# A change to a kernel

A Trainium2 kernel in raw Bass. Each change is traced through the code before it is run; then its result is given, and at the end why.

## The inputs

From the reference program:

~~~python
D_MODEL = 1024
BATCH = 1
SEQ = 512
DEPTH = 2
N_HEADS = 16
N_KV_HEADS = 2
HEAD_DIM = 64
GROUP = N_HEADS // N_KV_HEADS
ROT_DIM = HEAD_DIM // 4
ROPE_THETA = 500000.0
WINDOW = 128
BLOCK = 128
CONV_CH = D_MODEL // 2
CONV_WIDTH = 31
D_FF = -(-(8 * D_MODEL) // (3 * 256)) * 256
EPS = 1e-6
Q_W = N_HEADS * HEAD_DIM
KV_W = N_KV_HEADS * HEAD_DIM
IN_W = Q_W + 2 * KV_W + 2 * CONV_CH + 2 * D_MODEL
SPLITS = tuple(int(s) for s in np.cumsum([Q_W, KV_W, KV_W, CONV_CH, CONV_CH, D_MODEL])[:])
DEPTH_2 = 1
EXPAND = 2
D_MIX = EXPAND * D_MODEL
D_SSD = D_MIX // 2
D_SB = D_MIX - D_SSD
N_SSD_HEADS = D_SSD // HEAD_DIM
N_SB_HEADS = D_SB // HEAD_DIM
SSD_GROUPS = 2
SSD_STATE = 128
CONV_WIDTH_2 = 4
D_CONV = D_SSD + 2 * SSD_GROUPS * SSD_STATE
SSD_CHUNK = 128
SB_BLOCK = 128
D_FF_2 = -(-8 * D_MODEL // (3 * 256)) * 256
N_MOD = 6
IN_SPLITS = [int(s) for s in np.cumsum([D_SSD, D_CONV, N_SSD_HEADS, D_SB, D_SB])]
D_IN_PROJ = IN_SPLITS[-1] + D_SB
def setup_inputs(seed=0):
    out = dict(first_inputs(seed))
    for name, value in second_inputs(seed + 1).items():
        if name != "x":
            out[name + "_2"] = value
    return out
def setup_inputs(seed=0):
    import zlib
    import numpy as np
    out = dict(_drawn_inputs(seed))
    spreads = {}
    factors = {'norm_mix': 4.391,
     'q_norm': 8.0,
     'k_norm': 8.0,
     'sinks': 8.0,
     'conv_b': 2.93,
     'conv_ln_g': 5.027,
     'conv_ln_b': 5.571,
     'norm_ffn': 2.827,
     'b_ada_2': 5.878,
     'norm1_w_2': 8.0,
     'conv_b_2': 64.0,
     'd_skip_2': 200.0,
     'ssd_norm_w_2': 173.07,
     'q_norm_w_2': 80.627,
     'k_norm_w_2': 86.918,
     'norm2_w_2': 22.727}
    for name, (base, spread) in spreads.items():
        noise = np.random.default_rng([zlib.crc32(name.encode()), seed]).standard_normal(out[name].shape)
        drawn = base * np.exp(spread * noise) if base else spread * noise
        out[name] = __import__('jax').numpy.asarray(drawn.astype(out[name].dtype))
    for name, factor in factors.items():
        out[name] = (out[name] * factor).astype(out[name].dtype)
    return out
~~~

## The kernel

This version passes the check below. Parts that the changes do not touch are left out, as marked.

~~~python
import concourse.bass as bass
from concourse import mybir
from contextlib import ExitStack
F32, F32R, BF16, I32 = mybir.dt.float32, mybir.dt.float32r, mybir.dt.bfloat16, mybir.dt.int32
ACT, ALU = mybir.ActivationFunctionType, mybir.AluOpType
AX = mybir.AxisListType
P, T, D = 128, 512, 1024
KT = D // P
BLK = T // P
DEPTH = 2
HD, NH = 64, 16
FT = 22
# ... lines 13 to 22 left out
    at, out = 0, {}
# ... lines 24 to 27 left out
LAYER_PARAMS, LAYER_COLS = columns([("norm_mix", KT), ("norm_ffn", KT), ("qk_gain", 9), ("sink", NH),
# ... lines 29 to 34 left out
CONSTS, N_CONSTS = columns([("ident", P), ("ones", P), ("halves", 64), ("later", P), ("keep", P), ("swap", P),
                            ("cos", T), ("sin", T)])
def build(nc, x_t, stream, ada, params, consts, masks, out_t):
    ctx = ExitStack()
    with ctx:
        def sb(name, shape, dt=F32, on=ctx):
            return on.enter_context(nc.sbuf_tensor(name, shape, dt))
        def stage(name):
            return ctx.enter_context(nc.semaphore(name))
# ... lines 44 to 56 left out
        win_mask, diag_mask = sb("win_mask", [P, 2 * 2 * P], BF16), sb("diag_mask", [P, P], BF16)
        ident_bf = sb("ident_bf", [P, P], BF16)
# ... lines 59 to 64 left out
        neg_sink = sb("neg_sink", [P, NH])
        row_max, neg_max, sink_arg = sb("row_max", [P, 2, 4]), sb("neg_max", [P, 2, 4]), sb("sink_arg", [P, 2, 4])
        touched = row_max[:, 1, 0:1]
        den, sink_exp, rden = sb("den", [P, 2, 4]), sb("sink_exp", [P, 2, 4]), sb("rden", [P, 2, 4])
# ... lines 69 to 76 stand in the diff
            conv = sb("conv", [P, CT, T], F32, region)
            q_floor, k_root, k_rstd = (sb(n, [P, w], F32, region) for n, w in (("q_floor", BLK), ("k_root", 2 * BLK), ("k_rstd", 2 * BLK)))
            q_root, q_scale, q_minus = (sb(n, [P, BLK * NH], F32, region) for n in ("q_root", "q_scale", "q_minus"))
# ... lines 80 to 88 left out
        with ExitStack() as region:
# ... lines 90 to 94 left out
            with ExitStack() as before_heads:
# ... lines 96 to 99 left out
                to_end, whole = sb("to_end", [P, BLK, NH], F32, before_heads), sb("whole", [P, BLK, NH], F32, before_heads)
            sb("under_v2", [P, BLK, D], F32, region)
            acs_t = sb("acs_t", [P, T], F32, region)
            dt_acs = sb("dt_acs", [P, 2, BLK, NH], F32, region)
# ... lines 104 to 117 left out
        bank = ctx.enter_context(nc.psum_tensor("bank", [P, 8, T], F32))
# ... lines 119 to 123 left out
        part_at = [slice(SB_FIRST, SB_ALL), slice(0, SB_FIRST)]
# ... lines 125 to 142 left out
        lin_free = stage("lin_free")
        k_wide, k_spread, rows_scaled, turned_rows = (stage(n) for n in ("k_wide", "k_spread", "rows_scaled", "turned_rows"))
# ... lines 145 to 151 stand in the diff
        merged, mh_ready, ml_ready = stage("merged"), stage("mh_ready"), stage("ml_ready")
        ffn_silu, ffn_act, ah_ready, al_ready = (stage(n) for n in ("ffn_silu", "ffn_act", "ah_ready", "al_ready"))
# ... lines 154 to 174 left out
        square_sums = stage("square_sums")
        sum_ready = stage("sum_ready")
# ... lines 177 to 183 stand in the diff
        ssd_added = stage("ssd_added")
        def par_l(l, name, j=0, n=1):
# ... lines 186 to 193 left out
        ident, ones, swap, halves = cst_of("ident"), cst_of("ones"), cst_of("swap"), cst_of("halves")
        cos, sin = cst_of("cos"), cst_of("sin")
        minus_later, keep = cst_of("later"), cst_of("keep")
        minus_ones, head_blocks = keep, swap
        SQ_MIX, SQ_QK, SQ_LN, SQ_FFN, SQ_LAYER = 0, 8, 17, 21, 29
        M_U, M_K, M_KSPREAD, M_V, M_VT, M_GU, M_LAYER = 0, 8, 12, 18, 19, 21, 65
# ... lines 200 to 204 left out
        EARLY_GATES, AHEAD = 2, 2
# ... lines 206 to 220 left out
        PAIRS = NH // 2
# ... lines 222 to 230 left out
        pick = block_sum[:, 0:NH]
# ... lines 232 to 240 left out
        END_AT = 2 * BLK * NH
        acc_of = lambda i: bank[:, 4 + i % 3, :]
        half_cols = [slice(0, T // 2), slice(T // 2, T)]
# ... lines 244 to 249 left out
        RSTD_AT = END_AT + BLK * NH
# ... lines 251 to 254 left out
        def rotary(t, first, n):
            at = slice(R_AT + first, R_AT + first + n)
# ... lines 257 to 262 stand in the diff
            sp.dma_start(raw[:, 0, :], stream[0]).then_inc(raw_in[0], 16)
            sp.dma_start(par[:, 0:KT], params[:, 0:KT]).then_inc(norm_in, 16)
# ... lines 265 to 268 left out
            first = CONSTS["keep"][0]
# ... lines 270 to 320 left out
        def _(pool):
            def rest(c, slot, raw_slot):
                pool.wait_ge(hi_ready, c + 1)
                nc.gpsimd.tensor_tensor(wl[:, slot, :], raw[:, raw_slot, :], wh[:, slot, :].bitcast(F32),
                                        ALU.subtract).then_inc(lo_ready, 1)
# ... lines 326 to 364 left out
            def ssd_rest(t):
                pool.wait_ge(ssdh_ready, t + 1)
                nc.gpsimd.tensor_tensor(sl_[:, t, :], z[:, t, :], sh_[:, t, :].bitcast(F32), ALU.subtract).then_inc(ssdl_ready, 1)
# ... lines 368 to 373 left out
            def square_rest(i):
                item = SB + S_HEADS + i
                pool.wait_ge(sq_ready, item + 1)
                nc.gpsimd.tensor_tensor(square_lo[:, i % 2, :], tmp[:, item % 2, :], square_hi[:, i % 2, :].bitcast(F32), ALU.subtract).then_inc(square_split, 1)
# ... lines 378 to 395 left out
            def soft_rest(t, p, e):
                pool.wait_ge(soft_ready, piece(t, p, e) + 1)
                nc.gpsimd.tensor_tensor(soft_lo[:, e, part_at[p]], soft[e][:, part_at[p]], soft_hi[:, e, part_at[p]].bitcast(F32), ALU.subtract).then_inc(soft_split, 1)
# ... lines 399 to 427 left out
        def _(act):
            links = [0]
            def link(instruction):
                links[0] += 1
                instruction.then_inc(act_linked, 1)
                act.wait_ge(act_linked, links[0])
# ... lines 434 to 439 left out
            def round_slot(c, slot, raw_slot, landed, wait_used=True):
# ... lines 441 to 443 left out
                af(wh[:, slot, :], raw[:, raw_slot, :], ACT.Copy).then_inc(hi_ready, 1)
# ... lines 445 to 456 left out
            def first_gained(t):
                act.wait_ge(x_in[t // 2], 16)
                af(hh[:, t, :], x[:, t, :], ACT.Copy, scale=par_l(0, "norm_mix", t)).then_inc(hh_ready, 1)
# ... lines 460 to 478 left out
            for l in range(DEPTH):
                c0, m0, s0 = l * C_LAYER, l * M_LAYER, l * SQ_LAYER
                if l:
                    for t in range(KT):
                        act.wait_ge(x_new, 16 * l - 8 + t + 1)
                        af(hh[:, t, :], x[:, t, :], ACT.Copy, scale=par_l(l, "norm_mix", t)).then_inc(hh_ready, 1)
# ... lines 485 to 487 left out
                    link(af(touched[:, :], eps[:, :], ACT.Sqrt))
                    root_of_sum(2 * l + 1)
                multiplied = [0]
                def products(i):
                    n = PRODUCTS_AT.get(i, 0)
                    for j in range(multiplied[0], multiplied[0] + n):
# ... lines 494 to 497 left out
                        else:
                            if j > 4:
                                act.wait_ge(tap_added, N_ADDS * l + j - 4)
                            af(th[:, 0, 4 + (j - 1) % 4, :], glu[:, 1, j:j + T], ACT.Copy, scale=w).then_inc(tap_ready, 1)
# ... lines 502 to 515 left out
                for t in range(KT):
# ... lines 517 to 520 left out
                    af(q[:, t, :], bank[:, M_Q[t] % 4, :], ACT.Copy, scale=par_l(l, "qk_gain", 1 + t)).then_inc(lin_free, 1)
                    if t == 0:
                        root_of(s0 + SQ_QK + 1, k_root[:, :], bank[:, 4, KSUM:KSUM + 2 * BLK], 1.0 / HD)
# ... lines 524 to 526 left out
                for n in range(BLK):
                    last = af(q_root[:, n * NH:n * NH + NH], bank[:, 4, QSUM + n * NH:QSUM + n * NH + NH], ACT.Sqrt, bias=q_floor[:, n:n + 1])
# ... lines 529 to 538 left out
                    round_chunk(c0 + C_GATE + g + RW)
                for g in range(EARLY_GATES):
                    gate(g)
# ... lines 542 to 581 stand in the diff
                    af(q[:, 2 * j:2 * j + 2, n * P:n * P + P],
# ... lines 583 to 599 stand in the diff
                        for t in range(CT):
                            act.wait_ge(centred, CT * l + (t + 1 if t < 3 else CT))
# ... lines 602 to 605 left out
                    if g == LN_HI:
                        for t in range(CT):
                            act.wait_ge(silu_ready, CT * l + t + 1)
                            af(ch[:, t, :], conv[:, t, :], ACT.Copy, scale=0.5).then_inc(ch_ready, 1)
                    if g:
# ... lines 611 to 616 stand in the diff
                after_out(0)
                probs_out(14)
# ... lines 619 to 631 left out
                for t in range(KT):
# ... lines 633 to 636 left out
                    af(hh[:, t, :], x[:, t, :], ACT.Copy, scale=par_l(l, "norm_ffn", t)).then_inc(hh_ready, 1)
# ... lines 638 to 641 left out
                with act.Fori(0, FT // 2) as i:
                    for p in range(2):
# ... lines 644 to 648 left out
                        af(ah[:, bass.ts(i * 2 + p, T)], tmp[:, 4 + p, :], ACT.Copy).then_inc(ah_ready, 1)
# ... lines 650 to 664 left out
            def norm1_gain(t):
                af(norm1_gained[:, t, :], x[:, t, :], ACT.Copy, scale=mod_gain[:, 0, t:t + 1]).then_inc(gained, 1)
# ... lines 667 to 669 left out
            link(af(touched[:, :], eps[:, :], ACT.Sqrt))
            act.wait_ge(mod_ready, 2)
            for t in range(6):
                act.wait_ge(x_new, XN - 8 + t + 1)
                norm1_square(t, slice(0, T)).then_inc(sq_ready, 1)
# ... lines 675 to 680 left out
            for u in range(2 * KT):
                h, t = u // KT, u % KT
                act.wait_ge(xn_ready, u + 1)
                af(hh[:, t, half_cols[h]], norm1_shift[u % 4], ACT.Copy).then_inc(hh_ready, 1)
# ... lines 685 to 694 left out
            af(neg_a[:, :], par_m("a_log"), ACT.Exp).then_inc(neg_a_ready, 1)
# ... lines 696 to 698 left out
            for i in range(XT + 1):
# ... lines 700 to 706 left out
                if i == 11:
                    act.wait_ge(end_diff, 1)
                    af(whole[:, :, :].rearrange("p a b -> p (a b)"), bank[:, 7, END_AT:END_AT + BLK * NH], ACT.Exp)
                    af(to_end[:, :, :], to_end[:, :, :], ACT.Exp).then_inc(end_exp, 1)
# ... lines 711 to 714 left out
            def exp_within(t):
                for e in range(2):
                    act.wait_ge(run_diff, 2 * t + e + 1)
                    af(within[t % 2][e], within[t % 2][e], ACT.Exp).then_inc(diff_exp, 1)
            def exp_across(t):
                act.wait_ge(run_diff, 2 * t + 2)
                for e in range(2):
                    af(bank[:, e, :], bank[:, e, :], ACT.Exp).then_inc(run_exp, 1)
# ... lines 723 to 730 left out
            for t in range(KT):
# ... lines 732 to 738 left out
                if t == 0:
                    for g in range(2):
                        act.wait_ge(bn_turned, g + 1)
                        af(bn[:, g, :, :].rearrange("p a b -> p (a b)"), bank[:, 4 + g, :], ACT.Copy).then_inc(bn_out, 1)
            def copy_v(t):
# ... lines 744 to 746 left out
                af(v_tmp[t % 2][:, :], bank[:, 6, :], ACT.Copy).then_inc(v2_copied, 1)
# ... lines 748 to 773 left out
            for t in range(KT):
# ... lines 775 to 779 left out
                af(sh_[:, t, :], z[:, t, :], ACT.Copy).then_inc(ssdh_ready, 1)
            def head_root_of(j):
                act.wait_ge(sq_used, SB + S_HEADS + j + 1)
                af(bank[:, HEAD_BANK[j], :], bank[:, HEAD_BANK[j], :], ACT.Sqrt, bias=eps[:, :], scale=1.0 / HD).then_inc(head_root, 1)
# ... lines 784 to 791 left out
            def heads_out(t):
                act.wait_ge(o_ready, t + 1)
                af(oh[:, t, :], bank[:, 7, :], ACT.Copy).then_inc(oh_ready, 1)
            act.preload_act_table_set("natural_log_exp_and_others")
            def log_of(t, p):
                for heads in [(0,), (1,)] if p else [(0, 1)]:
                    for e in heads:
                        act.wait_ge(abs_ready, piece(t, p, e) + 1)
                        af(log1p[e][:, part_at[p]], log1p[e][:, part_at[p]], ACT.Exp, scale=-1.0).then_inc(log_exp, 1)
# ... lines 801 to 803 left out
            def weights(t, p):
                for e in range(2):
                    act.wait_ge(cum_ready, piece(t, p, e) + 1)
                    af(weight[:, e, part_at[p]], logit[e][p], ACT.Exp).then_inc(weight_ready, 1)
# ... lines 808 to 826 left out
            def gain_of(t):
                af(x_gained[:, t, :], x[:, t, :], ACT.Copy, scale=mod_gain[:, 1, t:t + 1]).then_inc(gained, 1)
# ... lines 829 to 842 left out
            for u in range(2 * KT):
                h, t = u // KT, u % KT
                act.wait_ge(xn_ready, 2 * KT + u + 1)
                af(hh[:, t, half_cols[h]], tmp[:, 2 + u % 4, half_cols[h]], ACT.Copy).then_inc(hh_ready, 1)
# ... lines 847 to 856 left out
            with act.Fori(0, FT // 2) as i:
                for p in range(2):
# ... lines 859 to 864 left out
                    af(ah[:, bass.ts(i * 2 + p, T)], tmp[:, 4 + p, :], ACT.Copy).then_inc(ah_ready, 1)
# ... lines 866 to 868 left out
        def _(dve):
# ... lines 870 to 872 left out
            def link(instruction):
                links[0] += 1
                instruction.then_inc(dve_linked, 1)
                dve.wait_ge(dve_linked, links[0])
# ... lines 877 to 895 left out
            nc.vector.memset(win_mask[:, :], 0.0).then_inc(zeros_ready, 1)
            def first_rest(c):
                dve.wait_ge(hi_ready, c + 1)
                tt(wl[:, c, :], raw[:, c, :], wh[:, c, :].bitcast(F32), ALU.subtract).then_inc(lo_ready, 1)
            for l in range(DEPTH):
                c0, m0 = l * C_LAYER, l * M_LAYER
                def gained_rest(nu, t, gain):
                    dve.wait_ge(hh_ready, 8 * nu + t + 1)
                    stt(hl[:, t, :], x[:, t, :], gain, hh[:, t, :].bitcast(F32), ALU.mult, ALU.subtract).then_inc(hl_ready, 1)
# ... lines 905 to 930 left out
                if l == 0:
# ... lines 932 to 936 left out
                    nc.vector.tensor_copy(win_mask[:, :], tmp[:, 4, :])
                    nc.vector.tensor_copy(diag_mask[:, :], tmp[:, 5, 0:P])
                    nc.vector.tensor_copy(ident_bf[:, :], ident).then_inc(consts_ready, 1)
                    dve.wait_ge(consts_ready, 1)
                link(ts(neg_sink[:, :], par_l(l, "sink", 0, NH), -1.0, None, ALU.mult))
                ts(par_l(l, "conv_w", 0, CT * TAPS), par_l(l, "conv_w", 0, CT * TAPS), 0.5, None, ALU.mult)
                link(nc.vector.memset(glu[:, :, 0:TAPS - 1], 0.0))
                dve.wait_ge(sum_ready, 2 * l + 1)
                ts(q_floor[:, :], bank[:, 5, 0:BLK], HD * EPS / D, HD * EPS * EPS, ALU.mult, ALU.add)
# ... lines 946 to 948 left out
                def taps(n):
                    for t, j in own[tapped[0]:tapped[0] + n]:
                        w, acc = par_l(l, "conv_w", t * TAPS + j), bank[:, max(5, 4 + t), :]
                        if j == 0:
                            link(ts(acc, glu[:, t, j:j + T], w, None, ALU.mult))
                        else:
                            link(stt(acc, glu[:, t, j:j + T], w, acc, ALU.mult, ALU.add))
# ... lines 956 to 978 left out
                for t in range(KT):
                    if t == 1:
                        invert(k_rstd[:, :], k_root[:, :])
                        nc.vector.tensor_copy(tmp[:, 2, :].rearrange("p (a b) -> p a b", b=HD), k_rstd[:, :].unsqueeze(2).to_broadcast([P, 2 * BLK, HD])).then_inc(k_wide, 1)
# ... lines 983 to 989 left out
                tt(v_t[:, :], bank[:, M_V % 4, :], rstd[:, :], ALU.mult).then_inc(lin_free, 1)
                taps(4)
                def gate(g, b):
                    dve.wait_ge(used, c0 + C_GATE + g + 1)
                    if g >= 2:
                        dve.wait_ge(gate_tanh, 16 * l + g - 1)
# ... lines 996 to 1026 stand in the diff
                def scaled_silu(t):
                    dve.wait_ge(conv_tanh, CT * l + t + 1)
                    stt(conv[:, t, :], tmp[:, LN_TMP[t], :], 1.0, conv[:, t, :], ALU.add, ALU.mult).then_inc(silu_ready, 1)
                def out_rest(t):
                    dve.wait_ge(ch_ready, CT * l + t + 1)
                    stt(cl[:, t, :], conv[:, t, :], 0.5, ch[:, t, :].bitcast(F32), ALU.mult, ALU.subtract).then_inc(cl_ready, 1)
# ... lines 1033 to 1046 left out
                def merged_rest(m):
                    dve.wait_ge(mh_ready, KT * l + m + 1)
                    stt(ml[:, m, :], tmp[:, 4 + m % 2, :], 0.5, mh[:, m, :].bitcast(F32), ALU.mult, ALU.subtract).then_inc(ml_ready, 1)
                maxima(0)
                maxima(1)
                gate(2, 6)
                normalise(0)
# ... lines 1054 to 1059 stand in the diff
                    if g == LN_VAR:
                        dve.wait_ge(ln_summed, l + 1)
# ... lines 1062 to 1065 left out
                    elif g < CO_FROM:
                        maxima(g + AHEAD)
                    if g == LN_SUM:
# ... lines 1069 to 1071 left out
                        link(tt(tmp[:, 5, :], conv[:, 2, :], conv[:, 3, :], ALU.add))
# ... lines 1073 to 1077 left out
                    if g == LN_SQUARES:
                        dve.wait_ge(sq_ready, l * SQ_LAYER + SQ_LN + CT)
                        tt(tmp[:, 0, :], tmp[:, 0, :], tmp[:, 1, :], ALU.add)
                        link(tt(tmp[:, 4, :], tmp[:, 4, :], tmp[:, 5, :], ALU.add))
                        tt(tmp[:, 0, :], tmp[:, 0, :], tmp[:, 4, :], ALU.add).then_inc(sq_used, CT)
                    if g < CO_FROM:
# ... lines 1084 to 1088 left out
                        if g == LN_REST:
                            maxima(g + AHEAD)
                        if g in (4, 8, 12):
                            dve.wait_ge(pv_out, 16 * l + g)
# ... lines 1093 to 1096 left out
                        normalise(g + AHEAD)
# ... lines 1098 to 1102 left out
                                dve.wait_ge(conv_normed, CT * l + t + 1)
                                ts(conv[:, t, :], conv[:, t, :], par_l(l, "ln_g", t), par_l(l, "ln_b", t), ALU.mult, ALU.add).then_inc(conv_scaled, 1)
# ... lines 1105 to 1116 stand in the diff
                gate_conv(3, 1)
                merge(3)
# ... lines 1119 to 1124 stand in the diff
                merged_rest(KT - 4)
                merged_rest(KT - 3)
                gate_conv(KT - 2, 2)
                gate_conv(KT - 1, 3)
                dve.wait_ge(pv_out, 16 * l + 16)
# ... lines 1130 to 1145 left out
                with dve.Fori(0, FT // 2) as i:
                    for p in range(2):
# ... lines 1148 to 1158 left out
                        tt(al[:, bass.ts(i * 2 + p, T)], tmp[:, 4 + p, :], ah[:, bass.ts(i * 2 + p, T)].bitcast(F32), ALU.subtract).then_inc(al_ready, 1)
                dve.wait_ge(cond_ready, 1)
                for a in range(24):
# ... lines 1162 to 1169 left out
                    if kk == KT - 1:
                        link(nc.vector.transpose(tmp_flat[:, 2 * T:4 * T], ada_acc[:, j, :]))
                        link(nc.vector.reduce_sum(mod_part[:, 32 * j:32 * j + 32], tmp_flat[:, 2 * T:4 * T].rearrange("p (a b) -> p a b", b=32), AX.X))
                for quarter in range(1, 4):
                    link(tt(mod_part[0:32, :], mod_part[0:32, :], mod_part[32 * quarter:32 * quarter + 32, :], ALU.add))
# ... lines 1175 to 1177 left out
                for quarter in range(4):
                    at = slice(32 * quarter, 32 * quarter + 32)
# ... lines 1180 to 1229 left out
            def norm1_rest(u):
                h, t = u // KT, u % KT
                dve.wait_ge(hh_ready, 8 * N1 + u + 1)
                tt(hl[:, t, half_cols[h]], norm1_shift[u % 4], hh[:, t, half_cols[h]].bitcast(F32), ALU.subtract).then_inc(hl_ready, 1)
# ... lines 1234 to 1246 left out
            for i in range(XT):
# ... lines 1248 to 1259 left out
                if i == 2:
# ... lines 1261 to 1270 left out
                    tt(running_split[HD:P, :], acs_t[HD:P, :], running_split[HD:P, :].bitcast(F32), ALU.subtract).then_inc(dt_ready, 1)
                if i == 5:
                    dve.wait_ge(dt_turned, 1)
                    nc.vector.tensor_copy(dt_acs[:, :, :, :].rearrange("p a b c -> p (a b c)"), bank[:, 7, 0:2 * BLK * NH]).then_inc(dt_acs_ready, 1)
                if i == 8:
                    dve.wait_ge(end_ready, 1)
                    nc.vector.tensor_copy(rstd_col, bank[:, 7, RSTD_AT:RSTD_AT + BLK])
                    tt(to_end[:, :, :].rearrange("p a b -> p (a b)"), bank[:, 7, END_AT:END_AT + BLK * NH], acs_n.rearrange("p a b -> p (a b)"), ALU.subtract).then_inc(end_diff, 1)
# ... lines 1279 to 1282 left out
            for g in range(2):
                dve.wait_ge(cb_ready, g + 1)
                tt(cb[:, g, :].rearrange("p (a b) -> p a b", a=BLK), bank[:, 6, :].rearrange("p (a b) -> p a b", a=BLK) if g == 0 else bank[:, 7, :].rearrange("p (a b) -> p a b", a=BLK),
                                 keep.unsqueeze(1).to_broadcast([P, BLK, P]), ALU.mult).then_inc(cb_out, 1)
            for u in range(8):
# ... lines 1288 to 1291 left out
                tt(xg[:, b, hf * T:hf * T + T].rearrange("p (a b) -> p a b", b=HD),
                                   bank[:, 4 + u % 4, :].rearrange("p (a b) -> p a b", b=HD),
                                   dt_n[:, b, 8 * hf:8 * hf + 8].unsqueeze(2).to_broadcast([P, 8, HD]), ALU.mult).then_inc(xg_ready, 1)
# ... lines 1295 to 1389 left out
            def absolute(t, p, e):
                dve.wait_ge(logit_ready, piece(t, p, e) + 1)
                ts(log1p[e][:, part_at[p]].bitcast(I32), logit[e][p].bitcast(I32), 0x7FFFFFFF, None, ALU.bitwise_and).then_inc(abs_ready, 1)
# ... lines 1393 to 1407 left out
            def heads_out(t):
                dve.wait_ge(oh_ready, t + 1)
                tt(ol[:, t, :], bank[:, 7, :], oh[:, t, :].bitcast(F32), ALU.subtract).then_inc(ol_ready, 1)
# ... lines 1411 to 1453 left out
            def shifted_rest(u):
                h, t = u // KT, u % KT
                dve.wait_ge(hh_ready, 8 * N2 + 8 + u + 1)
                tt(hl[:, t, half_cols[h]], tmp[:, 2 + u % 4, half_cols[h]], hh[:, t, half_cols[h]].bitcast(F32), ALU.subtract).then_inc(hl_ready, 1)
# ... lines 1458 to 1475 left out
            with dve.Fori(0, FT // 2) as i:
                for p in range(2):
# ... lines 1478 to 1486 left out
                    tt(al[:, bass.ts(i * 2 + p, T)], tmp[:, 4 + p, :], ah[:, bass.ts(i * 2 + p, T)].bitcast(F32), ALU.subtract).then_inc(al_ready, 1)
# ... lines 1488 to 1494 left out
        def _(pe):
# ... lines 1496 to 1546 left out
            for l in range(DEPTH):
# ... lines 1548 to 1570 left out
                else:
                    def zeros(n):
                        for _ in range(n):
                            last = mm(bank[:, 7, :], win_mask[:, 0:P], win_mask[:, :], start=True, stop=True)
# ... lines 1575 to 1620 left out
                for t in range(1, KT):
# ... lines 1622 to 1625 left out
                    if t == 2:
                        pe.wait_ge(k_wide, l + 1)
                        pe.wait_ge(lin_free, m0 + M_KSPREAD - 3)
                        for n in range(BLK):
                            last = mm(bank[:, M_KSPREAD % 4, n * P:n * P + P], tmp[:, 2, n * P:n * P + P], ident, start=True, stop=True)
# ... lines 1631 to 1637 left out
                for b in range(BLK):
                    last = nc.tensor.transpose(bank[:, M_VT % 4, b * P:b * P + P], v_t[:, b * P:b * P + P], ident)
                last.then_inc(vt_turned, 1)
                tile(c0 + C_GATE + 1, (c0 + C_GATE + 1) % RW, M_V % 4, hh, hl)
                def scores(g):
                    n, j = group(g)
                    lo, b = (P if n == 0 else 0), 2 * (g % 2)
# ... lines 1645 to 1647 left out
                    if g == 0:
                        pe.wait_ge(consts_ready, 1)
                        pe.wait_ge(lin_free, m0 + M_VT + 1)
                        pe.wait_ge(gate_free, 16 * l + 1)
# ... lines 1652 to 1667 stand in the diff
                    pe.wait_ge(lo_ready, c + 1)
                    if m == 0:
                        pe.wait_ge(gate_free, 16 * l + 16)
                    elif m == 1:
                        pe.wait_ge(exp_ready, 16 * l + 15)
# ... lines 1673 to 1685 left out
                for g in range(16):
                    n, j = group(g)
# ... lines 1688 to 1695 left out
                    if g > CO_FROM:
                        out(2 * (g - CO_FROM), 6)
# ... lines 1698 to 1710 stand in the diff
                    if g + AHEAD < 16:
                        scores(g + AHEAD)
# ... lines 1713 to 1722 left out
                    if g == 15:
                        pe.wait_ge(exp_ready, 16 * l + 16)
                        out(KT - 2, 2)
                        out(KT - 1, 3)
# ... lines 1727 to 1737 stand in the diff
                pe.wait_ge(co_out, KT * l + KT - 2)
                two_tiles(c0 + C_WO, mh, ml, with_merged)
# ... lines 1740 to 1778 left out
            def last_two(m, first, width):
                ends = []
                for kk in (FT - 2, FT - 1):
                    at = slice(kk * T + first, kk * T + first + width)
                    slot, w, dst = (cd + kk) % RW, slice(m * P, m * P + P), bank[:, m, first:first + width]
                    mm(dst, wh[:, slot, w], ah[:, at], start=False, stop=first > 0, skip_group_check=first > 0)
                    mm(dst, wh[:, slot, w], al[:, at], start=False, stop=first > 0, skip_group_check=first > 0)
                    ends.append(mm(dst, wl[:, slot, w], ah[:, at], start=False, stop=first > 0 or kk == FT - 1, skip_group_check=first > 0))
# ... lines 1787 to 1807 left out
            def lin(c, m, before=lambda kk: None):
                pe.wait_ge(lin_free, m - 3)
                tile(c, c % RW, m % 4, hh, hl, before)
# ... lines 1811 to 1948 left out
            def between(i):
                def put(kk):
                    if i == 0 and kk == 6:
                        turn_v(KT - 1)
                        sum_y(1)
                    if kk in SQUARES_IN[i]:
                        head_squares(SQUARES_IN[i][kk])
                return put
            for i in range(16):
                if i == 0:
                    pe.wait_ge(across_ready, NH)
# ... lines 1960 to 2113 left out
def arrange(inputs):
    import numpy as np
    f = {name: np.asarray(a) for name, a in inputs.items()}
    heads = np.arange(NH * HD).reshape(NH, HD)
    pairs = np.stack([heads[:NH // 2], heads[NH // 2:]], axis=1).reshape(-1)
# ... lines 2119 to 2121 left out
    turned = np.concatenate([np.arange(16, HD), np.arange(16), HD + np.arange(HD)])
    turned_pairs = pairs.reshape(-1, 2 * HD)[:, turned].reshape(-1)
    def weave(a, b):
        return np.stack([a, b], axis=1).reshape(-1, P, D)
# ... lines 2126 to 2128 left out
    for l in range(DEPTH):
        w = f["w_in"][l]
        at = np.cumsum([0, NH * HD, P, P, CT * P, CT * P, D, D])
# ... lines 2132 to 2134 left out
        chunks += [weave(tiles(wug), tiles(wu)), tiles(wk[:, turned]), tiles(wq[:, turned_pairs]), tiles(wv), tiles(wga[:, pairs]), tiles(wgb[:, pairs]),
                   co, tiles(f["w_out"][l][pairs]), weave(tiles(gu[:, :FT * P]), tiles(gu[:, FT * P:])),
                   f["w_down"][l].reshape(FT, P, D)]
        two = lambda g: np.concatenate([g, g])[:, None]
        cols += [col(f["norm_mix"][l]), col(f["norm_ffn"][l]), two(f["k_norm"][l])[turned], np.repeat(two(f["q_norm"][l])[turned], 8, axis=1),
                 np.broadcast_to(f["sinks"][l][None], (P, NH)),
# ... lines 2141 to 2143 left out
    at = np.cumsum([0, D, XT * P, NH, D, D, D])
    wz, wxbc, wdt, wq, wk, wv = (w[:, a:b] for a, b in zip(at[:-1], at[1:]))
    wdt = np.concatenate([wdt, np.zeros((D, HD - NH), w.dtype)] * 2, axis=1)
# ... lines 2147 to 2149 left out
    few = lambda v: np.concatenate([v, np.zeros(HD - NH, v.dtype)] * 2)[:, None]
    cols += [col(f["c_2"][0]), col(f["b_ada_2"][0]), col(f["norm1_w_2"][0]), col(f["norm2_w_2"][0]),
             f["conv_w_2"][0].reshape(4, XT, P).transpose(2, 1, 0).reshape(P, XT * 4), col(f["conv_b_2"][0]),
             few(f["dt_bias_2"][0]), few(f["a_log_2"][0]), col(np.repeat(f["d_skip_2"][0], HD)), col(f["ssd_norm_w_2"][0]),
             two(f["q_norm_w_2"][0]), two(f["k_norm_w_2"][0])]
    stream = np.concatenate(chunks)
    par = np.concatenate(cols, axis=1)
    i = np.arange(P)
    cst = np.zeros((P, N_CONSTS), np.float32)
    def put(name, value):
        a, n = CONSTS[name]
        cst[:, a:a + n] = value
    put("ident", np.eye(P))
    put("ones", 1.0)
    sw = np.zeros((P, P))
# ... lines 2165 to 2167 left out
    put("swap", sw)
    hv = np.zeros((P, 64))
# ... lines 2170 to 2176 stand in the diff
    cs, sn = np.ones((P, T), np.float32), np.zeros((P, T), np.float32)
    for at in range(0, P, 16):
        cs[at:at + 8], cs[at + 8:at + 16] = np.cos(ang), np.cos(ang)
        sn[at:at + 8], sn[at + 8:at + 16] = -np.sin(ang), np.sin(ang)
    put("cos", cs)
    put("sin", sn)
    s = np.arange(2 * P)[None, :]
    rel = i[:, None] + P - s
    win = np.where((rel >= 0) & (rel < P), 0.0, NEG).astype(np.float32)
    masks = np.concatenate([win, win, np.where(i[:, None] >= i[None, :], NEG, 0.0)], axis=1).astype(np.float32)
# ... lines 2187 to 2189 left out
def kernel(**inputs):
    import numpy as np
# ... lines 2192 to 2195 left out
    for name, a in arrange(inputs).items():
        a = np.ascontiguousarray(a)
# ... lines 2198 to 2202 left out
    out = np.asarray(r.results[0]["out_t"])
    return out.transpose(2, 1, 0).reshape(1, T, D)
~~~

## The check

Each version is built for the chip and then run in the instruction-level simulator with its race detector on. The run must end, and the outputs must be finite and agree with the reference within bounds. A version can fail by a data race, a semaphore race, a deadlock, NaN or inf, wrong values, a read of memory that it has not written, or a refusal by the build. The simulator fills memory that was never written with NaN and refuses most reads of bytes that still belong to an earlier tile.

## Change 1, to the kernel above

~~~diff
--- before.py
+++ after.py
@@ -69,8 +69,8 @@
         with ExitStack() as region:
             q = sb("q", [P, KT, T], F32, region)
             th = sb("th", [P, 2, KT, T], F32, region)
-            prob = sb("prob", [P, 2, 4, 2 * P], F32, region)
-            prob_t = sb("prob_t", [P, 2, 4, P], F32, region)
+            prob = sb("prob", [P, 2, 4, P], F32, region)
+            prob_t = sb("prob_t", [P, 2, 2, 4, P], F32, region)
             k = sb("k", [P, T], F32, region)
             v_t, v = sb("v_t", [P, T], F32, region), sb("v", [P, BLK, P], F32, region)
             glu = sb("glu", [P, CT, T + TAPS - 1], F32, region)
@@ -145,7 +145,8 @@
         rows_in, rows_back = [stage(f"rows_in{b}") for b in range(3)], [stage(f"rows_back{b}") for b in range(3)]
         half_tanh, glu_ready, vt_turned = (stage(n) for n in ("half_tanh", "glu_ready", "vt_turned"))
         scores_ready, max_ready, exp_ready, probs_ready = (stage(n) for n in ("scores_ready", "max_ready", "exp_ready", "probs_ready"))
-        turned, turned_out, pv_ready, pv_out = (stage(n) for n in ("turned", "turned_out", "pv_ready", "pv_out"))
+        turned, turned_out, kept_out, pv_ready, pv_out = (stage(n) for n in ("turned", "turned_out", "kept_out", "pv_ready", "pv_out"))
+        base_ready = stage("base_ready")
         gate_free, gate_tanh = stage("gate_free"), stage("gate_tanh")
         conv_ready, mean_ready, centred, conv_normed, conv_scaled, conv_tanh = (stage(n) for n in ("conv_ready", "mean_ready", "centred", "conv_normed", "conv_scaled", "conv_tanh"))
         silu_ready, ch_ready, cl_ready = stage("silu_ready"), stage("ch_ready"), stage("cl_ready")
@@ -177,7 +178,6 @@
         down_ready = stage("down_ready")
         soft_split, sums_ready = stage("soft_split"), stage("sums_ready")
         third_ready, third_joined, second_joined = stage("third_ready"), stage("third_joined"), stage("second_joined")
-        masked = stage("masked")
         v2_copied = stage("v2_copied")
         half_ready, x_half = stage("half_ready"), stage("x_half")
         down_half, x_down_half, z_ready = stage("down_half"), stage("x_down_half"), stage("z_ready")
@@ -257,6 +257,13 @@
             return k[at, :] if t == KT else q[at, t, :]
         def group(g):
             return g % 4, g // 4
+        def kept_before(l, g):
+            return 12 * l + g - (g + 3) // 4
+        def score_block(g, w):
+            b = 2 * (g % 2)
+            return bank[:, b:b + 2, :].rearrange("p a (c w d) -> p (a c) w d", c=2, w=2)[:, :, w, :]
+        turned_bank = lambda g: 5 - g % 2
+        v_step = v_t[:, :].rearrange("p (a b) -> p a b", a=BLK)
         block = ctx.enter_context(nc.Block())
         @block.sync
         def _(sp):
@@ -542,40 +549,35 @@
                     products(C_GATE + g)
                 def exps(g):
                     n, j = group(g)
-                    lo = P if n == 0 else 0
-                    b = 2 * (g % 2)
                     act.wait_ge(max_ready, 2 * (16 * l + g) + 1)
-                    if g >= 2:
-                        act.wait_ge(turned, 16 * l + g - 1)
                     for i in range(4):
-                        kv, at = i // 2, n * NH + 2 * (2 * j + i % 2) + i // 2
-                        af(prob[:, g % 2, i, lo:], bank[:, b + kv, (i % 2) * 2 * P + lo:(i % 2 + 1) * 2 * P], ACT.Exp,
+                        at = n * NH + 2 * (2 * j + i % 2) + i // 2
+                        af(prob[:, g % 2, i, :], prob[:, g % 2, i, :], ACT.Exp,
                            bias=neg_max[:, g % 2, i:i + 1], scale=q_scale[:, at:at + 1], accum_out=den[:, g % 2, i:i + 1])
                     act.wait_ge(max_ready, 2 * (16 * l + g) + 2)
                     af(sink_exp[:, g % 2, :], sink_arg[:, g % 2, :], ACT.Exp).then_inc(exp_ready, 1)
-                def put_mask(g):
-                    lo = P if group(g)[0] == 0 else 0
-                    b = 2 * (g % 2)
-                    act.wait_ge(exp_ready, 16 * l + g - 1)
-                    af(bank[:, b:b + 2, :].rearrange("p a (c d) -> p (a c) d", c=2)[:, :, lo:],
-                       win_mask[:, lo:2 * P].unsqueeze(1).to_broadcast([P, 4, 2 * P - lo]), ACT.Copy).then_inc(masked, 1)
+                def base(g):
+                    act.wait_ge(scores_ready, 16 * l + g + 1)
+                    if g >= 2:
+                        act.wait_ge(turned, 16 * l + g - 1)
+                    before = score_block(g, 0) if group(g)[0] else win_mask[:, P:2 * P].unsqueeze(1).to_broadcast([P, 4, P])
+                    af(prob[:, g % 2, :, :], before, ACT.Copy).then_inc(base_ready, 1)
                 def merged_hi(m):
                     act.wait_ge(merged, KT * l + m + 1)
                     af(mh[:, m, :], tmp[:, 4 + m % 2, :], ACT.Copy, scale=0.5).then_inc(mh_ready, 1)
                 def after_out(i):
                     act.wait_ge(used, c0 + C_CO + i + 1)
                     round_chunk(c0 + C_CO + i + RW)
+                base(0)
+                base(1)
                 exps(0)
                 exps(1)
-                put_mask(2)
                 gate(2)
                 def probs_out(g):
                     act.wait_ge(turned, 16 * l + g + 1)
-                    if g >= 1:
-                        act.wait_ge(pv_ready, 16 * l + g)
-                    if group(g)[0] > 0:
-                        af(prob_t[:, 0, :, :], bank[:, 4, :].rearrange("p (a b) -> p a b", a=4), ACT.Copy)
-                    af(prob_t[:, 1, :, :], bank[:, 5, :].rearrange("p (a b) -> p a b", a=4), ACT.Copy).then_inc(turned_out, 1)
+                    if g >= 2:
+                        act.wait_ge(pv_ready, 16 * l + g - 1)
+                    af(prob_t[:, g % 2, 0, :, :], bank[:, turned_bank(g), :].rearrange("p (a b) -> p a b", a=4), ACT.Copy).then_inc(turned_out, 1)
                 def attention_out(g):
                     n, j = group(g)
                     act.wait_ge(pv_ready, 16 * l + g + 1)
@@ -583,17 +585,16 @@
                        bank[:, 7, 0:2 * P].rearrange("p (a b) -> p a b", a=2), ACT.Copy).then_inc(pv_out, 1)
                 for g in range(CO_FROM):
                     probs_out(g)
+                    if g + AHEAD < 16:
+                        base(g + AHEAD)
                     if g in (LN_TANH, LN_TANH + 1):
                         for t in (0, 1) if g == LN_TANH else (2, 3):
                             act.wait_ge(conv_scaled, CT * l + t + 1)
                             af(tmp[:, LN_TMP[t], :], conv[:, t, :], ACT.Tanh, scale=0.5).then_inc(conv_tanh, 1)
                     if g == 0:
-                        put_mask(3)
                         gate(3)
                     if g + AHEAD < 16:
                         exps(g + AHEAD)
-                    if g + 2 * AHEAD < 16:
-                        put_mask(g + 2 * AHEAD)
                     if g == 0:
                         products(C_GATE + 2)
                     if g == LN_MEAN:
@@ -611,6 +612,7 @@
                         gate(g + 3)
                     attention_out(g)
                 probs_out(13)
+                base(15)
                 exps(15)
                 attention_out(13)
                 merged_hi(0)
@@ -996,31 +998,41 @@
                     tt(tmp[:, 2 + g % 2, :], bank[:, b, :], rstd[:, :], ALU.mult).then_inc(gate_free, 1)
                 gate(0, M_Q[6] % 4)
                 dve.wait_ge(vt_turned, l + 1)
-                nc.vector.tensor_copy(v[:, :, :], bank[:, M_VT % 4, :].rearrange("p (a b) -> p a b", a=BLK)).then_inc(lin_free, 2)
+                v_bank = bank[:, M_VT % 4, :].rearrange("p (a b) -> p a b", a=BLK)
+                link(nc.vector.tensor_copy(v[:, :, :], v_bank))
+                tt(v_step[:, 1:BLK, :], v_bank[:, 1:BLK, :], v[:, 0:BLK - 1, :], ALU.subtract).then_inc(lin_free, 2)
                 invert(q_scale[:, :], q_root[:, :])
                 ts(q_minus[:, :], q_scale[:, :], -1.0, None, ALU.mult)
                 taps(len(own) - tapped[0])
                 gate(1, M_V % 4)
                 def maxima(g):
                     n, j = group(g)
-                    lo, b, s = (P if n == 0 else 0), 2 * (g % 2), g % 2
+                    s = g % 2
                     pairs_of = lambda ap: ap.rearrange("p (c t) -> p c t", c=2)
                     of_heads = lambda ap: pairs_of(ap)[:, :, 2 * j:2 * j + 2]
                     dve.wait_ge(scores_ready, 16 * l + g + 1)
-                    link(nc.vector.reduce_max(row_max[:, s, :], bank[:, b:b + 2, :].rearrange("p a (c d) -> p (a c) d", c=2)[:, :, lo:], AX.X))
+                    dve.wait_ge(base_ready, 16 * l + g + 1)
+                    link(nc.vector.copy_predicated(prob[:, s, :, :], minus_later.bitcast(I32).unsqueeze(1).to_broadcast([P, 4, P]), score_block(g, 1)))
+                    link(nc.vector.reduce_max(row_max[:, s, :], prob[:, s, :, :], AX.X))
                     minus = q_minus[:, n * NH + 4 * j:n * NH + 4 * j + 4].rearrange("p (t c) -> p c t", c=2)
                     link(tt(pairs_of(row_max[:, s, :]), pairs_of(row_max[:, s, :]), minus, ALU.mult))
                     tt(pairs_of(neg_max[:, s, :]), pairs_of(row_max[:, s, :]), of_heads(neg_sink[:, :]), ALU.min).then_inc(max_ready, 1)
                     dve.wait_ge(max_ready, 2 * (16 * l + g) + 1)
                     tt(pairs_of(sink_arg[:, s, :]), of_heads(par_l(l, "sink", 0, NH)), pairs_of(neg_max[:, s, :]), ALU.add).then_inc(max_ready, 1)
                 def normalise(g):
-                    (n, j), s = group(g), g % 2
-                    lo = P if n == 0 else 0
+                    s = g % 2
                     dve.wait_ge(exp_ready, 16 * l + g + 1)
                     link(tt(den[:, s, :], den[:, s, :], sink_exp[:, s, :], ALU.add))
                     link(nc.vector.reciprocal(rden[:, s, :], den[:, s, :]))
-                    w = 2 * P - lo
-                    tt(prob[:, s, :, lo:], prob[:, s, :, lo:], rden[:, s, :].unsqueeze(2).to_broadcast([P, 4, w]), ALU.mult).then_inc(probs_ready, 1)
+                    tt(prob[:, s, :, :], prob[:, s, :, :], rden[:, s, :].unsqueeze(2).to_broadcast([P, 4, P]), ALU.mult).then_inc(probs_ready, 1)
+                def keep_own(g):
+                    if group(g)[0] == 0:
+                        return
+                    dve.wait_ge(turned, 16 * l + g + 1)
+                    if g >= 2:
+                        dve.wait_ge(pv_ready, 16 * l + g - 1)
+                    tt(prob_t[:, g % 2, 1, :, :], bank[:, turned_bank(g), :].rearrange("p (a b) -> p a b", a=4),
+                       keep.unsqueeze(1).to_broadcast([P, 4, P]), ALU.mult).then_inc(kept_out, 1)
                 def gate_attention(m):
                     dve.wait_ge(gate_tanh, 16 * l + m + 1)
                     stt(q[:, m, :], th[:, 1, m, :], 1.0, q[:, m, :], ALU.add, ALU.mult).then_inc(gated, 1)
@@ -1054,6 +1066,7 @@
                 normalise(1)
                 gate(3, 4)
                 for g in range(CO_FROM):
+                    keep_own(g)
                     if g == LN_MEAN:
                         dve.wait_ge(mean_ready, l + 1)
                         ts(tmp[:, 5, :], bank[:, 6, :], -1.0 / (CT * P), None, ALU.mult).then_inc(mean_out, 1)
@@ -1105,12 +1118,14 @@
                         if g == LN_TANH:
                             scaled_silu(0)
                             scaled_silu(1)
+                keep_own(13)
                 maxima(15)
                 merge(0)
                 gate_conv(1, 1)
                 normalise(15)
                 merge(1)
                 gate_conv(2, 6)
+                keep_own(14)
                 merged_rest(0)
                 merge(2)
                 merged_rest(1)
@@ -1119,6 +1134,7 @@
                 merged_rest(2)
                 merged_rest(3)
                 gate_conv(4, 6)
+                keep_own(15)
                 merge(4)
                 gate_conv(5, 1)
                 merge(5)
@@ -1652,16 +1668,13 @@
                     if g == 1:
                         pe.wait_ge(gate_free, 16 * l + EARLY_GATES)
                     if g >= 2:
-                        pe.wait_ge(masked, 14 * l + g - 1)
-                    else:
-                        for kv in range(2):
-                            mm(bank[:, b + kv, :], ident_bf[:, :], win_mask[:, :], start=True, stop=False, skip_group_check=True)
+                        pe.wait_ge(max_ready, 2 * (16 * l + g - 1))
                     for i in range(2):
                         c = i * 2 * P
                         for kv in range(2):
                             half = slice(HD * kv, HD * kv + HD)
                             last = mm(bank[:, b + kv, c + lo:c + 2 * P], q[half, 2 * j + i, n * P:n * P + P],
-                                      k[half, (n - 1) * P + lo:n * P + P], start=False, stop=True, skip_group_check=True)
+                                      k[half, (n - 1) * P + lo:n * P + P], start=i == 0, stop=True, skip_group_check=True)
                     last.then_inc(scores_ready, 1)
                 def out(m, b):
                     c = c0 + C_CO + m // 2
@@ -1698,13 +1711,13 @@
                     pe.wait_ge(probs_ready, 16 * l + g + 1)
                     if g == 0:
                         pe.wait_ge(conv_ready, (CT - 1) * (l + 1))
-                    else:
-                        pe.wait_ge(turned_out, 16 * l + g)
                     if g == 1:
                         pe.wait_ge(gate_free, 16 * l + 4)
-                    for w in range(1 if n == 0 else 0, 2):
-                        for i in range(4):
-                            last = nc.tensor.transpose(bank[:, 4 + w, i * P:i * P + P], prob[:, g % 2, i, w * P:w * P + P], ident)
+                    if g >= 2:
+                        pe.wait_ge(turned_out, 16 * l + g - 1)
+                        pe.wait_ge(kept_out, kept_before(l, g - 1))
+                    for i in range(4):
+                        last = nc.tensor.transpose(bank[:, turned_bank(g), i * P:i * P + P], prob[:, g % 2, i, :], ident)
                     last.then_inc(turned, 1)
                     if g == CO_FROM:
                         out(0, 6)
@@ -1727,11 +1740,16 @@
                     pe.wait_ge(turned_out, 16 * l + g + 1)
                     if g >= 1:
                         pe.wait_ge(pv_out, 16 * l + g)
-                    for w in range(1 if n == 0 else 0, 2):
+                    for kv in range(2):
+                        half = slice(HD * kv, HD * kv + HD)
+                        last = mm(bank[half, 7, 0:2 * P], v[:, max(n - 1, 0), half], prob_t[:, g % 2, 0, 2 * kv:2 * kv + 2, :].rearrange("p a b -> p (a b)"),
+                                  start=True, stop=n == 0)
+                    if n:
+                        pe.wait_ge(kept_out, kept_before(l, g + 1))
                         for kv in range(2):
                             half = slice(HD * kv, HD * kv + HD)
-                            last = mm(bank[half, 7, 0:2 * P], v[:, n - 1 + w, half], prob_t[:, w, 2 * kv:2 * kv + 2, :].rearrange("p a b -> p (a b)"),
-                                      start=w == (1 if n == 0 else 0), stop=w == 1)
+                            last = mm(bank[half, 7, 0:2 * P], v_step[:, n, half], prob_t[:, g % 2, 1, 2 * kv:2 * kv + 2, :].rearrange("p a b -> p (a b)"),
+                                      start=False, stop=True)
                     last.then_inc(pv_ready, 1)
                 def with_merged(kk):
                     pe.wait_ge(ml_ready, KT * l + kk + 1)
@@ -2170,7 +2188,7 @@
     hv[:64, 30] = 1.0
     hv[64:, 31] = 1.0
     put("halves", hv)
-    put("later", -1.0 * (i[:, None] >= i[None, :]))
+    put("later", np.where(i[:, None] >= i[None, :], -1.0, 0.0))
     put("keep", i[:, None] <= i[None, :])
     inv = np.float32(500000.0) ** (-np.arange(0, 16, 2, dtype=np.float32) / np.float32(16))
     ang = np.arange(T, dtype=np.float32)[None, :] * inv.astype(np.float32)[:, None]
~~~

### Trace

1. Hunks in order.
 - `prob` becomes [P,2,4,128] and `prob_t` becomes [P,2,2,4,128]; per partition 8192+4096 B becomes 4096+8192 B.
 - Semaphores `kept_out` and `base_ready` are added and `masked` is dropped.
 - Helpers `kept_before`, `score_block`, `turned_bank` (5 for even g, 4 for odd) and `v_step` (a view of `v_t`) are added.
 - Scalar engine: `exps` works in place on `prob`. `base` replaces `put_mask`. `probs_out` makes one copy into slot g%2. `base(g+2)` follows `probs_out(g)`, and `base(15)` follows `probs_out(13)`.
 - Vector engine: `v_step` is formed, `maxima` gains `copy_predicated`, `normalise` covers 128 columns, and `keep_own` is added at five places.
 - Tensor engine: scores lose the mask matmuls and wait `max_ready`. Transposes use one bank per group. PV uses `v` of the previous block plus `v_step`.
 - Host: "later" becomes `np.where(..., -1.0, 0.0)`.

2. Algebra. With window and block both 128, row i sees s>i of the previous block and s<=i of its own, so 128 columns hold both. `base` puts the previous block (w=0) in `prob`. `copy_predicated` overwrites where `minus_later` is nonzero, that is i>=s. The old product gave -0.0 off the mask, whose int32 bits are nonzero; the host hunk makes it +0.0, so the predicate is right. For n=0 the base is `win_mask[:, P:2*P]`: rel = i-s, giving 0 at s<=i and NEG beyond. The zeros are overwritten and NEG stays, so Exp gives 0.

3. PV. `prob_t` has s on partitions, and `keep` is partition <= column, that is s<=i. The sum over all s of p·v[n-1], plus the kept part times (v[n]-v[n-1]), equals the old result. For n=0, `v[:, max(n-1,0)]` is v[0], with `stop=n == 0`. `v_step[:, 0]` is never written as a step, and is never read because of `if n:`.

4. Is `v_t` free when `v_step` overwrites it? Its last readers are the four transposes; `last.then_inc(vt_turned, 1)` sits on the fourth, and the skill's TensorE page says matmuls complete in program order. The Vector engine waits `vt_turned`. The copy into `v` is linked before it is subtracted. `lin_free` rises from 19 to 21 only on the subtraction, and scores(0) waits `m0 + M_VT + 1` = 20, so every later PV follows the write.

5. Score accumulation without the mask matmul. Each bank b+kv gets i=0 with `start=True` and i=1 with `start=False`. The first clears the bits of the whole 2 KiB bank, so the second, on columns 256 upward, finds clear bits and overwrites. For n=0 only 128:256 and 384:512 are written; `score_block(g,1)` reads exactly those, and `score_block(g,0)` is not read. The merged (a c) index has stride 256, order kv*2+i, matching `at` in `exps`.

6. Reuse of score banks. scores(2) waits `max_ready` 2*(16l+1) = 32l+2, which is both increments of maxima(0). That maxima waited `base_ready` 16l+1, so `base(0)`, which for n=0 reads `win_mask`, is finished, and the link finished the w=1 read. At g=15 the value is 32l+28, both increments of maxima(13). The old exp read of the bank no longer exists, so dropping `masked` removes nothing needed.

7. `prob` slot. base(2) waits `turned` 16l+1, so transposes(0) are done. `copy_predicated` waits `base_ready`; `reduce_max` follows a link; `exps` waits the first `max_ready` increment of its group; `normalise` waits `exp_ready`. The `turned` wait taken out of `exps` now precedes the write in `base`.

8. Transposed banks. g=0 writes bank 5 after `conv_ready`; g=1 writes bank 4 after `gate_free` 16l+4, which covers `gate(3, 4)`. g=2 waits `turned_out` 16l+1 and `kept_before(l,1)` = 12l. g=3 waits 12l+2-1 = 12l+1, which is keep_own(1). g=15 waits 12l+14-4 = 12l+10: groups 0..13 less 0,4,8,12 is ten. PV(15) waits 12l+12, so later users of banks 4 and 5 on the Tensor engine follow the last reads.

9. Do both engines read one transposed bank together? `probs_out(g)` and `keep_own(g)` each wait `turned` and neither waits for the other, so Scalar and Vector reads of bank 4 or 5 may overlap. The skill's PSUM page measures such read pairs as a collision on silicon. The values are only read here, so no ordering of data is lost; a simulator that counts read against read would object. That stays open as a risk, not a shown data race.

10. `prob_t` slots. For g>=2 both writers wait `pv_ready` 16l+g-1, so PV(g-2) is complete. PV(g) waits `turned_out` 16l+g+1, then `kept_before(l, g+1)` for n>0. At g=1 that is 12l+2-1 = 12l+1, exactly keep_own(1). Layer 1 starts after layer 0's PV(15), through the wait on `pv_out` 16l+16.

11. Deadlock, start. base(1) waits scores(1), which waits `gate_free` 16l+2; the Vector engine issues gate(1) before maxima(0), so no exp is needed. base(2) waits scores(2), which needs maxima(0) and transposes(0), both free of later Scalar work. At a middle trip g=5, keep_own(5) waits transposes(5), needing normalise(5) from Vector trip 3 and keep_own(3). PV(4) needs no keep. Hidden waits on the Tensor engine in that trip cannot be checked.

12. Deadlock, end. keep_own(13) precedes maxima(15); base(15) sits where exps(15) already blocked. keep_own(14) follows gate_conv(2,6), whose out(2,6) comes before transposes(14). PV(14) needs keep_own(14) and probs_out(14), which follows merged_hi(0) from merge(0). out(4,6) comes before transposes(15), and gate_conv(4,6) before keep_own(15), then PV(15). No cycle in the printed lines.

13. Operands and constants. `copy_predicated` has one PSUM input, an int32 mask and SBUF output; `keep_own` has one PSUM input. `keep` and `later` come by DMA; the lines splitting that load at `CONSTS["keep"][0]` are left out. `minus_ones` shares the columns of `keep`, but the later `cb` product still uses them as `keep`. Net one semaphore is added; the total cannot be formed.

14. Weighing. No certain fault appears on any traced schedule. The riskiest new access is `keep_own` reading a transposed bank beside `probs_out`; against overwriting it is closed by `pe.wait_ge(kept_out, kept_before(l, g - 1))`. The remaining doubts are the read-read bank overlap and hidden waits. A pass is the forecast.

Verdict before the run: it passes the check (chance of passing: 73 in 100).

### Result

The version failed with a data race.

~~~text
PsumBankConflict: PSUM bank conflict (core 0): DVE READ(bank) and the earlier Activation READ(bank) both use PSUM bank 4, partitions 0-31, and nothing orders them: the earlier instruction is Activation instruction #130 and engine DVE is only synchronized with Activation instructions through #128.
Prior Instruction I-1392 : ACT Activation wait:S[turned]>=2 out=[dt.float32@prob_t_set+1024:[[2048, 128], [1, 512]]] in=[dt.float32@bank_set+2048:[[4096, 128], [1, 512]], 0, 1, 0] func=ActivationFunctionType.Copy  update:S[turned_out]++1
Current Instruction I-4201 : DVE TensorTensor wait:S[turned]>=2 out=[dt.float32@prob_t_set+1536:[[2048, 128], [1, 512]]] in=[dt.float32@bank_set+2048:[[4096, 128], [1, 512]], dt.float32@cst_set+448:[[1728, 128], [0, 4], [1, 128]]] op=AluOpType.mult  update:S[kept_out]++1
~~~

## Trying a fix

Step 9 found this: the Activation read of bank 4 is `probs_out(1)`, the DVE read is `keep_own(1)`, and both wait only `turned` >= 2. The repair makes `keep_own` wait `turned_out`, and moves `keep_own(15)` behind `merge(5)` so that this wait cannot close a cycle.

~~~diff
--- before.py
+++ after.py
@@ -1029,5 +1029,5 @@
                     if group(g)[0] == 0:
                         return
-                    dve.wait_ge(turned, 16 * l + g + 1)
+                    dve.wait_ge(turned_out, 16 * l + g + 1)
                     if g >= 2:
                         dve.wait_ge(pv_ready, 16 * l + g - 1)
@@ -1135,8 +1135,8 @@
                 merged_rest(3)
                 gate_conv(4, 6)
-                keep_own(15)
                 merge(4)
                 gate_conv(5, 1)
                 merge(5)
+                keep_own(15)
                 merged_rest(KT - 4)
                 merged_rest(KT - 3)
~~~

`turned_out` 16l+g+1 is raised by the copy in `probs_out(g)`, so every `keep_own` read follows the Activation read of its bank, and the next transposes there already wait `kept_out`. The new risk is a deadlock: Vector trip g now waits for the end of Scalar trip g-1, whose hidden layer-norm and gate waits are likely fed by earlier Vector trips. The late `keep_own(15)` still precedes the `pv_out` wait. A fault hidden further on remains possible. Chance of passing: 77 in 100.

The patched version passed the check.

The pass confirms that waiting for `turned_out` cures the conflict; the patched version was not run on a chip. The two reads of one bank no longer overlap. Making `probs_out` wait for `kept_out` would also order the two reads, but no run tried it. Moving `keep_own(15)` guessed at left-out lines: no run shows it was needed, and "cannot close a cycle" claims too much. "Vector trip g now waits" is false for groups 0, 4, 8 and 12, where `keep_own` returns.

## Why change 1 failed

The deciding rule is in the check's message and in the Trainium skill's PSUM page: two engines may not access one bank and quadrant at once, even when both only read. The page measures ScalarE-read against VectorE-read as `PSUM_COLLISION`, mostly with wrong data (this kernel on a chip: not run). In the printed lines before the change, only the Scalar engine read the transposed probabilities from banks 4 and 5.

The trace in hindsight. Step 9 found the pair and then set it aside with "The values are only read here, so no ordering of data is lost". That assumed read against read is harmless, although the PSUM page cited in the same step measures it as a collision, and such readers mostly get wrong data. Calling it "not a shown data race" was false by this check, since no wait in print orders one reader after the other. The `pv_ready` wait that both add from g = 2 does not order them either.

Step 14 repeated the error by saying that no certain fault appears and by ranking the overlap as a mere doubt. The protection it named, `pe.wait_ge(kept_out, kept_before(l, g - 1))`, orders later writes against the Vector read, not the two reads against each other. The patched version supplies that missing order. The counts in steps 6, 8 and 10 recompute correctly.

To carry over. When a change gives a second engine a read of a PSUM bank and quadrant that another engine already reads, check that a wait or a chain of waits orders one reader after the other; a shared wait on the producer does not order them, and read against read still conflicts.
